# A change to a kernel

A Trainium2 kernel in raw Bass. Each change is traced through the code before it is run; then its result is given, and at the end why.

## The inputs

From the reference program:

~~~python
D_MODEL = 1024
BATCH = 1
SEQ = 512
DEPTH = 2
DEC_BATCH = 1
DEC_SEQ = 32
PAST_LEN = 1024
CHUNK = 64
Q_BLOCK = 128
D_PLE = 256
SB_HEADS = 8
SB_HEAD_DIM = 64
MLA_HEADS = 8
MLA_NOPE = 64
MLA_ROPE = 32
MLA_V = 64
KV_LORA = 128
D_FF = 2816
CONV_W = 3
ROPE_THETA = 10000.0
EPS = 1e-6
SB_W = SB_HEADS * SB_HEAD_DIM
MLA_QW = MLA_HEADS * (MLA_NOPE + MLA_ROPE)
MLA_OW = MLA_HEADS * MLA_V
IN_COLS = 3 * SB_W + MLA_QW + KV_LORA + MLA_ROPE + 2 * D_MODEL
SPLIT_POINTS = (SB_W, 2 * SB_W, 3 * SB_W, 3 * SB_W + MLA_QW, 3 * SB_W + MLA_QW + KV_LORA,
                3 * SB_W + MLA_QW + KV_LORA + MLA_ROPE, 3 * SB_W + MLA_QW + KV_LORA + MLA_ROPE + D_MODEL)
SB_SCALE = SB_HEAD_DIM ** -0.5
MLA_SCALE = (MLA_NOPE + MLA_ROPE) ** -0.5
kernel_name = 'stickbreak_mla_convffn_stream_step'
~~~

The reference program's inputs, by name, type and shape:

~~~text
x_prompt: float32 [1, 512, 1024]
x_sample: float32 [1, 32, 1024]
p_prompt: float32 [2, 1, 512, 256]
p_sample: float32 [2, 1, 32, 256]
cache_sb_k: float32 [2, 1, 1024, 8, 64]
cache_sb_v: float32 [2, 1, 1024, 8, 64]
cache_mla_ckv: float32 [2, 1, 1024, 128]
cache_mla_krope: float32 [2, 1, 1024, 32]
state_ffn_conv: float32 [2, 1, 2, 5632]
w_in: float32 [2, 1024, 4512]
ckv_gain: float32 [2, 128]
w_uk: float32 [2, 128, 8, 64]
w_uv: float32 [2, 128, 8, 64]
w_proj_sb: float32 [2, 512, 1024]
w_proj_mla: float32 [2, 512, 1024]
w_out: float32 [2, 1024, 1024]
g_pre_mix: float32 [2, 1024]
g_post_mix: float32 [2, 1024]
g_pre_ffn: float32 [2, 1024]
g_post_ffn: float32 [2, 1024]
w_up: float32 [2, 1024, 5632]
conv_w: float32 [2, 3, 5632]
conv_b: float32 [2, 5632]
w_down: float32 [2, 2816, 1024]
w_ple_gate: float32 [2, 1024, 1024]
w_ple_proj: float32 [2, 256, 1024]
~~~

## The kernel

This version passes the check below. Parts that the changes do not touch are left out, as marked.

~~~python
from contextlib import ExitStack
import concourse.bass as bass
import numpy as np
from concourse import mybir
F32 = mybir.dt.float32
F32R = mybir.dt.float32r
BF16 = mybir.dt.bfloat16
ALU = mybir.AluOpType
ACT = mybir.ActivationFunctionType
P = 128
DEPTH = 2
D = 1024
KT = D // P
SEQ, DEC, PAST = 512, 32, 1024
T = SEQ + DEC
# ... lines 16 to 19 left out
SH, SD = 8, 64
MH, NOPE, ROPE, MV, LORA = 8, 64, 32, 64, 128
CHUNK = 64
# ... lines 23 to 28 left out
NEG = -1e30
PAIRS = SH // 2
# ... lines 31 to 45 left out
STREAM = [("c", 0), ("kr", 0), ("q", 0), ("k", 0), ("v", 0), ("v", 1), ("q", 1), ("k", 1), ("ukuv", 0), ("qr", 0),
# ... lines 47 to 56 left out
ST_AT = {c: n for n, c in enumerate(STREAM)}
# ... lines 58 to 61 left out
def ring_slot(layer, c):
    return (layer * NST + ST_AT[c]) % SLOTS
# ... lines 64 to 81 left out
def build(nc, x_in, p_in, wstream, vec, kc, vc, cct, cc, krc, consts, trig,
          y_out, k_out, v_out, c_out, kr_out, conv_out):
    top = ExitStack()
    with top:
        def sb(name, shape, dt=F32, stack=top):
# ... lines 87 to 92 left out
        masks = sb("masks", [P, 5, P], BF16)
        epsb = sb("epsb", [P, 1])
        ident_b = masks[:, 0]
# ... lines 96 to 100 left out
            R = sb("R", [P, RW], F32R, shared)
        RF = sb("RF", [P, RW])
        with ExitStack() as shared:
            Ar = sb("Ar", [P, KT * T], F32R, shared)
# ... lines 105 to 113 left out
        k_tail = sb("k_tail", [P, 2, PAIRS, DEC], F32R)
# ... lines 115 to 117 left out
        def carve(buf, off, *dims):
            n = int(np.prod(dims))
            assert off + n <= buf.shape[1], (off, n)
            ap = buf[:, off:off + n]
            if len(dims) == 1:
                return ap
            names = "abcde"[:len(dims)]
            s = {names[i]: dims[i] for i in range(1, len(dims))}
            return ap.rearrange(f"p ({' '.join(names)}) -> p {' '.join(names)}", **s)
        def reg(off, *dims):
            return carve(R, off, *dims)
        o_sb = reg(0, 2, PAIRS, T)
        b = 2 * PAIRS * T
        qk = reg(b, 2, 2, 2, T)
        o_ml = reg(b, 2, PAIRS, T)
# ... lines 133 to 139 left out
        kn = reg(b2, 2, 2, SEQ)
        b3 = b2 + 4 * QB * P
        q_smp = reg(b3 + 2 * PAIRS * P, 2, PAIRS, P)
        vm = reg(b3, 2, 2, QB, P)
        ol_s = reg(b3, 2, 2 * P)
        b4 = b3 + 4 * PAIRS * P
        v_tail = reg(b4, 2, PAIRS, P)
        krT = reg(b4 + 2 * PAIRS * P, 2, T)
        cT = reg(b4 + 2 * PAIRS * P + 2 * T, 2, T)
        b5 = b4 + 2 * PAIRS * P + 4 * T
        qr_smp = reg(b5, 2, 2, P)
        ql_smp = reg(b5 + 4 * P, 2, MH, DEC)
        ctok = reg(b5 + 4 * P + 2 * MH * DEC, 2, P)
        ukuv = reg(b5 + 6 * P + 2 * MH * DEC, 2, CW)
        mixin = reg(b + 2 * PAIRS * T, 2, KT, T)
        g_s = [reg(0, 2, 8, T), reg(16 * T, 2, 8, T)]
# ... lines 156 to 162 stand in the diff
        bt = carve(xf, 0, 2, SW)
        om = carve(xf, 2 * SW, 2, SW + 1)
        o_tok = carve(acc, 0, 2, 2 * P)
        rsum, negmax, top3 = small[:, 0:4], small[:, 4:8], small[:, 8:11]
        cos, sin = mix[:, 0, 0:T], mix[:, 1, 0:T]
        sq = [mix[:, 2, 0:T], mix[:, 3, 0:T]]
        tmp = [mix[:, 4, 0:T], mix[:, 5, 0:T]]
        kraw, vraw = sq
        craw, rope = acc[:, :], tmp
# ... lines 172 to 175 left out
        def gate_at(t):
            i, n = t[1] % 4, t[0] == "gb"
# ... lines 178 to 184 left out
        def z_view(n, w):
            return ps[:, ZB + 2 * (n % 2):ZB + 2 * (n % 2) + 2, 0:w]
# ... lines 187 to 191 left out
            return om[:, n % 2, 0:2 * 513].rearrange("p (r c) -> p r c", r=2)[:, :, 512 + by - w:512 + by]
        def wide(ap):
            return ap.rearrange("p (r c) -> p r c", r=2)
        def at_view(x, qb):
            o = qb * (qb + 1) // 2 * P
            return at[:, x, :, o:o + P * (qb + 1)]
        def backward(ap, n):
            return ap[:, n - 1::-1]
# ... lines 200 to 205 stand in the diff
        units += [("m", t, qb) for t in range(PAIRS) for qb in range(QB)] + [("M", 0, 0), ("M", 1, 0)]
        NU = len(units)
        STEPS = NU + 1
        def start(br, t):
            return units.index((br, t, 0))
        def spread(tiles, quotas):
            quarters, plan = [(t, i) for t in tiles for i in range(4)], []
            for n in quotas:
# ... lines 214 to 217 left out
        FILL = spread([("v", 1), ("q", 1), ("k", 1), ("qr", 0), ("v", 2), ("q", 2), ("k", 2), ("qr", 1), ("v", 3), ("q", 3), ("k", 3),
                       ("qn", 0), ("ga", 0), ("gb", 0), ("qn", 1),
                       ("ga", 1), ("gb", 1), ("qn", 2), ("qn", 3), ("ga", 2), ("gb", 2), ("ga", 3), ("gb", 3)],
# ... lines 221 to 225 left out
        AHEAD = {start(br, t) + d: [("pv" + h + br, t)] for br in "sm" for t in range(PAIRS) for h, d in (("a", 3), ("b", 5))}
# ... lines 227 to 292 left out
        AT = {t: n for n, t in enumerate(PT)}
# ... lines 294 to 301 left out
        ACT_ONLY = {"qr", "rt", "ukt", "sv", "nm", "out", "plep"}
        DVE_ONLY = {"c", "kr", "v", "ga", "gb", "ya", "yb", "upg", "upv"}
# ... lines 304 to 321 left out
        def released(c):
            if c[0] in ("ukuv", "CT", "CR"):
                return "w_lo", ST_AT[c] + 1
# ... lines 325 to 327 left out
        EARLY = [t for s in range(NS) for t, i in fills(s) if i == 3 and t[0] in ("ga", "gb")]
        LATE = [t for s in range(NS, STEPS) for t, i in fills(s) if i == 3 and t[0] in ("ga", "gb")]
        GATES = EARLY + LATE + [t for t in MIXES if t[0] in ("ga", "gb")]
        ROPES = {("kr", 0): 0, ("qr", 0): 1, ("qr", 1): 2}
        names = ("w_hi w_lo p_done act_read dve_read vec_in trig_in act_step dve_step "
                 "sq_done acc_done rstd_done xn_used rt_set c_sq k_scaled xn_hi xn_lo r_mul x_add sq2_done sq2_sum zeroed "
                 "v_st k_raw k_st "
                 "z_done w_done b_done r_done a_done at_tr at_hi at_lo "
                 "ones_set cache_used "
                 "x_st x_back c_hi c_lo c_st rope_done rope_hi rope_lo kr_st "
                 "m_neg e_done p_scaled sig "
                 "mi_raw mi_hi mi_lo conv0 tail_done conv2 gelu_done g_raw g_hi g_lo "
# ... lines 340 to 346 stand in the diff
            block = st.enter_context(nc.Block())
            @block.sync
            def _(sp_):
                first = wstream[0, CHUNK_AT[STREAM[0]]]
                sp_.dma_start(raw[:, 0, 1, 0:CW // 2], first[:, 0:CW // 2]).then_inc(pre["c_in"], 16)
                for k in range(KT):
                    sp_.dma_start(xT[:, k], x_in[k * P:(k + 1) * P]).then_inc(pre[f"x_in{k}"], 16)
                    if k == 0:
                        sp_.dma_start(raw[:, 0, 1, CW // 2:CW], first[:, CW // 2:CW]).then_inc(raw_in[0], 16)
                sp_.dma_start(raw[:, 1, 1], wstream[0, CHUNK_AT[STREAM[1]]]).then_inc(raw_in[1], 16)
                sp_.dma_start(con[:], consts[:, 0:2 * P]).then_inc(pre["con_in"], 16)
                sp_.dma_start(raw[:, 2, 1], wstream[0, CHUNK_AT[STREAM[2]]]).then_inc(raw_in[2], 16)
                sp_.dma_start(late, consts[:, C_MD:C_MD + 4 * P]).then_inc(pre["late_in"], 16)
                sp_.dma_start(mix[:, 0:2, 0:T], trig.rearrange("p (a t) -> p a t", a=2)).then_inc(SS[0]["trig_in"], 16)
                x_dram = y_out.rearrange("(k p) t -> p k t", p=P)
                for layer in range(DEPTH):
# ... lines 363 to 377 left out
                    def load_to(n):
                        while state[0] < n:
                            i = state[0]
                            c, n_raw = STREAM[i], layer * NST + i
                            dst, arrived = raw[:, n_raw % SLOTS, 1, 0:chunk_floats(c)], raw_in[n_raw % SLOTS]
                            if n_raw >= SLOTS:
                                sem, value = released(STREAM[(n_raw - SLOTS) % NST])
                                sp_.wait_ge((S if i >= SLOTS else old)[sem], value)
                            if c[0] == "v":
                                f = slice(c[1] * P, (c[1] + 1) * P)
                                for k in range(KT // 2):
                                    sp_.dma_start(dst[:, 2 * k * P:2 * (k + 1) * P].rearrange("p (k f) -> p k f", f=P),
                                                  wstream[layer, CHUNK_AT[("v", k)]].rearrange("p (k f) -> p k f", k=2)[:, :, f]
                                                  ).then_inc(arrived, 16)
                            elif c[0] == "pp":
                                for i4 in range(KT // 2):
                                    sp_.dma_start(dst[:, i4 * PLE:(i4 + 1) * PLE],
                                                  wstream[layer, CHUNK_AT[("plep", KT // 2 * c[1] + i4)], :, 0:PLE]
                                                  ).then_inc(arrived, 16)
                            else:
                                if c[0] in ("K", "V"):
# ... lines 399 to 404 stand in the diff
                        sp_.wait_ge(S["x_st"], 16)
                    sp_.dma_start(xT[:], x_dram if layer > 0 else x_in.rearrange("(k p) t -> p k t", p=P)).then_inc(S["x_back"], 16)
                    sp_.dma_start(mix[:, 0:2, 0:T], p_in[layer].rearrange("(k p) t -> p k t", p=P)).then_inc(S["p_in"], 16)
                    load_to(ST_AT[("down", len(FFN_PARTS) - 1, 2)])
                    sp_.wait_ge(S["tail_done"], 2 * FT)
                    sp_.dma_start(conv_out[layer], ctail[:]).then_inc(S["conv_st"], 16)
                    if layer < DEPTH - 1:
                        load_to(ST_AT[("pleg", 5)])
                        sp_.wait_ge(S["r_mul"], 2 * KT)
                        sp_.wait_ge(S["xn_lo"], 3 * KT)
                        sp_.dma_start(vv[:], vec[layer + 1]).then_inc(SS[layer + 1]["vec_in"], 16)
                        sp_.dma_start(mix[:, 0:2, 0:T], trig.rearrange("p (a t) -> p a t", a=2)).then_inc(SS[layer + 1]["trig_in"], 16)
                    load_to(NST)
                    sp_.wait_ge(S["conv_st"], 16)
                    if layer == DEPTH - 1:
                        for j in range(KT - 1):
                            sp_.wait_ge(S["dve_read"], dread(("pleg", j)))
                            sp_.dma_start(x_dram[:, j], xT[:, j]).then_inc(pre["y_st"], 16)
                        sp_.wait_ge(pre["y_raw0"], 1)
                        sp_.dma_start(x_dram[:, KT - 1, 0:HT], xT[:, KT - 1, 0:HT]).then_inc(pre["y_st"], 16)
                        sp_.wait_ge(S["dve_read"], dread(("pleg", KT - 1)))
                        sp_.dma_start(x_dram[:, KT - 1, HT:T], xT[:, KT - 1, HT:T]).then_inc(pre["y_st"], 16)
                        sp_.wait_ge(pre["y_st"], 16 * (KT + 1))
            @block.gpsimd
            def _(pool):
                for layer in range(DEPTH):
                    S, old = SS[layer], SS[layer - 1]
                    PINNED = {("ukuv", 0): ukuv, ("CT", 0): ct_s[0], ("CT", 1): ct_s[1], ("CR", 0): cr_s[0], ("CR", 1): cr_s[1]}
                    for c, ch in enumerate(STREAM):
# ... lines 434 to 437 left out
                        if layer == 0 and ch in STREAM[0:2]:
                            if c == 0:
                                pool.wait_ge(pre["c_in"], 16)
# ... lines 441 to 444 left out
                            nc.gpsimd.tensor_copy(dst[:, 0, 0:w], part[:, 0:w]).then_inc(pre["half_hi"], 1)
                            pool.wait_ge(pre["half_hi"], c + 1)
                            nc.gpsimd.tensor_tensor(dst[:, 1, 0:w], part[:, 0:w], dst[:, 0, 0:w].bitcast(F32),
                                                    ALU.subtract).then_inc(pre["half_lo"], 1)
# ... lines 449 to 451 left out
                        if ch == ("CR", 0):
                            pool.wait_ge(S["p_done"], AT[("kv", PAIRS - 1)] + 1)
                        elif ch == ("CR", 1):
                            pool.wait_ge(S["p_done"], AT[("sv", 1)] + 1)
                        elif ch[0] == "CT":
                            pool.wait_ge(S["z_done"], start("m", PAIRS - 1))
                            pool.wait_ge(S["p_done"], AT[("ql", PAIRS - 2)] + 1)
# ... lines 459 to 462 left out
                        if ch == ("q", 0):
                            if layer == 0:
                                pool.wait_ge(pre["added"], KT - 4)
# ... lines 466 to 469 left out
                        fine = c <= ST_AT[("proj", 1)] or c >= ST_AT[("down", len(FFN_PARTS) - 1, 4)]
                        n_hi = 2 if fine and w == CW else 1
                        for i in range(n_hi):
                            f = slice(i * w // n_hi, (i + 1) * w // n_hi)
# ... lines 474 to 477 left out
                        for i in range(n_lo):
                            f = slice(i * w // n_lo, (i + 1) * w // n_lo)
                            ins = nc.gpsimd.tensor_tensor(dst[:, 1, f], part[:, f], dst[:, 0, f].bitcast(F32), ALU.subtract)
                        ins.then_inc(S["w_lo"], 1)
            @block.scalar
            def _(act):
# ... lines 484 to 486 left out
                for k in range(KT):
                    act.wait_ge(pre[f"x_in{k}"], 16)
                    nc.scalar.activation(xn[:, 0, k], xT[:, k], ACT.Copy,
                                         scale=vv[:, V_GPM + k:V_GPM + k + 1]).then_inc(SS[0]["xn_hi"], 1)
                for k in range(KT):
                    nc.scalar.activation(start_sq[k], xT[:, k], ACT.Square).then_inc(pre["squares"], 1)
                act.wait_ge(pre["eps_made"], 1)
                act.wait_ge(pre["summed"], 1)
                nc.scalar.activation(halves(rstd[:]), ps[:, 6:8, 0:HT], ACT.Ln, bias=epsb[:],
                                     scale=1.0 / D).then_inc(pre["logs"], 1)
                act.wait_ge(pre["logs"], 1)
                nc.scalar.activation(rstd[:], rstd[:], ACT.Exp, scale=-0.5).then_inc(pre["roots"], 1)
                x_dram = y_out.rearrange("(k p) t -> p k t", p=P)
                for layer in range(DEPTH):
# ... lines 501 to 556 left out
                    def rope_raw(n, t):
                        z = tile(t)
                        act.wait_ge(S["rope_lo"], n)
                        if n == 1:
                            act.wait_ge(S["kr_st"], 16)
                        ac(halves(rope[0]), z, ACT.Copy).then_inc(S["act_read"], 1)
                    def rope_parts(n):
                        act.wait_ge(S["rope_done"], n + 1)
                        if n == 0:
                            act.dma_start(kr_out[layer], rope[0][0:ROPE]).then_inc(S["kr_st"], 16)
                            ac(krT[:, 0], rope[0], ACT.Copy).then_inc(S["rope_hi"], 1)
                        else:
# ... lines 569 to 575 stand in the diff
                        ac(v_s[:, t[1] % 2, 0], z.rearrange("p (b l) -> p b l", l=P), ACT.Copy)
                        ac(v_tail[0:DEC, 0, t[1]], new, ACT.Copy)
                        ac(vraw[:, 0:SEQ], z, ACT.Copy)
                        ac(vtail[:], new, ACT.Copy).then_inc(S["act_read"], 1)
                        act.wait_ge(S["act_read"], aread(t))
                        act.dma_start(v_out[layer, 0:SEQ, f].rearrange("(b p) f -> p b f", p=P),
                                      vraw[:, 0:SEQ].rearrange("p (b f) -> p b f", f=P)).then_inc(S["v_st"], 16)
# ... lines 583 to 588 stand in the diff
                        ins.then_inc(S["act_read"], 1)
                    def qn_tile(t):
                        z = tile(t)
                        if t[1] >= 2:
                            act.wait_ge(S["z_done"], start("m", t[1] - 1))
                            act.wait_ge(S["p_done"], AT[("ql", t[1] - 2)] + 1)
                        ac(halves(qn[:, t[1] % 2, 0]), z, ACT.Copy).then_inc(S["act_read"], 1)
                    def gate(t):
# ... lines 597 to 618 left out
                    def ot_tile(t):
                        act.wait_ge(S["p_done"], AT[t] + 1)
                        for r in range(2):
                            ins = ac(o_sb[64 * r:64 * r + 64, 0, 2 * t[1]:2 * t[1] + 2, SEQ:T],
# ... lines 623 to 625 left out
                    def evacuate(t, s):
                        if t[0] in ("q", "k"):
                            qk_tile(t)
                        elif t[0] in ("v", "ga", "gb"):
# ... lines 630 to 632 left out
                        elif t[0] == "qr":
# ... lines 634 to 650 left out
                    def sigmoids(s):
                        br, t, qb = units[s]
                        w, i = P * (qb + 1), QB if br == "S" else qb
# ... lines 654 to 657 left out
                        if br == "S":
                            ac(om[:, s % 2, PAST:SW], bank(tail(s))[:, 0:DEC], ACT.Sigmoid, scale=neg)
                            ac(wide(om[:, s % 2, 0:PAST]), z_view(s, 512), ACT.Sigmoid, scale=neg).then_inc(S["w_done"], 1)
                        else:
                            ac(om_view(s, w), z_view(s, w), ACT.Sigmoid, scale=neg).then_inc(S["w_done"], 1)
                        if br == "S":
                            ac(bank(tail(s))[:, 0:DEC], bank(tail(s))[:, 0:DEC], ACT.Sigmoid, scale=pos)
                            ac(z_view(s, 512), z_view(s, 512), ACT.Sigmoid, scale=pos).then_inc(S["b_done"], 1)
                        else:
                            ac(z_view(s, w), z_view(s, w), ACT.Sigmoid, scale=pos).then_inc(S["b_done"], 1)
                    def exponents(s):
                        br, t, qb = units[s]
                        w, i, c = P * (qb + 1), s % 2, QB if br == "M" else qb
                        r_mla = rtok[:, R_MLA, c:c + 1]
                        act.wait_ge(S["m_neg"], s - NS + 1)
                        if br == "M":
                            ac(bank(tail(s))[:, 0:DEC], bank(tail(s))[:, 0:DEC], ACT.Exp, bias=negmax[:, 2 * i:2 * i + 1],
                               scale=r_mla, accum_out=rsum[:, 2 * i + 1:2 * i + 2])
                            ac(z_view(s, 512), z_view(s, 512), ACT.Exp, bias=negmax[:, 2 * i:2 * i + 1],
                               scale=r_mla, accum_out=rsum[:, 2 * i:2 * i + 1]).then_inc(S["e_done"], 1)
                            return
                        for r in range(2):
                            ins = ac(z_view(s, w)[:, r], z_view(s, w)[:, r], ACT.Exp, bias=negmax[:, 2 * i + r:2 * i + r + 1],
                                     scale=r_mla, accum_out=rsum[:, 2 * i + r:2 * i + r + 1])
                        ins.then_inc(S["e_done"], 1)
                    def weights_hi(n):
                        br, t, qb = units[n]
                        act.wait_ge(S["at_tr"], n + 1)
                        if br == "S":
                            act.wait_ge(S["p_done"], AT[("pvbs", 2 * t + 1)] + 1)
                            ac(aT_s[0:DEC, 0, PAST:PAST + P], bank(tail(n))[0:DEC, 0:P], ACT.Copy).then_inc(S["act_read"], 1)
                            ac(wide(aT_s[:, 0, 0:PAST]), z_view(n, 512), ACT.Copy).then_inc(S["at_hi"], 1)
                            return
                        if br == "M":
                            if t == 0:
                                act.wait_ge(S["p_done"], AT[("pvbm", PAIRS - 1)] + 1)
                            ac(pT_s[0:DEC, 0, CB, t * P:(t + 1) * P], bank(tail(n))[0:DEC, 0:P], ACT.Copy).then_inc(S["act_read"], 1)
                            ac(pT_s[:, 0, 0:CB, t * P:(t + 1) * P],
                               z_view(n, 512).rearrange("p r (b q) -> p (r b) q", q=P), ACT.Copy).then_inc(S["at_hi"], 1)
# ... lines 697 to 699 left out
                        elif t > 0 and qb in (0, 2):
                            act.wait_ge(S["p_done"], AT[(("pva" if qb == 0 else "pvb") + br, t - 1)] + 1)
                        ac(at_view(0, qb), z_view(n, P * (qb + 1)), ACT.Copy).then_inc(S["at_hi"], 1)
# ... lines 703 to 780 left out
                    def u_tile(t):
# ... lines 782 to 785 left out
                        ac(e[:, 2 + SEQ:4 + SEQ], vv[:, V_ST + 2 * f:V_ST + 2 * f + 2], ACT.Copy).then_inc(S["act_step"], 1)
# ... lines 787 to 835 left out
                    for j in range(KT):
                        if j == KT - 1 and layer == DEPTH - 1:
                            act.wait_ge(pre["y_done0"], 1)
                            z = ptile(("pleg", j))[:, 0]
                            ac(z, z, ACT.Sigmoid).then_inc(pre["y_gate0"], 1)
# ... lines 841 to 857 left out
                    act.wait_ge(S["v_st"], 32 * PAIRS)
                    act.wait_ge(S["k_st"], 16 * PAIRS)
# ... lines 860 to 862 left out
            def _(dve):
                nc.vector.memset(rstd[:], 0.0)
                nc.vector.memset(epsb[:], EPS).then_inc(pre["eps_made"], 1)
# ... lines 866 to 870 left out
                dve.wait_ge(pre["con_in"], 16)
                nc.vector.tensor_copy(masks[:, 0], ident).then_inc(pre["made"], 1)
                for k in range(3, KT):
                    if k > 3:
                        dve.wait_ge(pre["added"], k - 3)
                    dve.wait_ge(pre["squares"], k + 1)
                    nc.vector.tensor_tensor(acc[:], start_sq[2] if k == 3 else acc[:], start_sq[k],
                                            ALU.add).then_inc(pre["added"], 1)
                dve.wait_ge(pre["late_in"], 16)
                nc.vector.tensor_copy(masks[:, 1:5].rearrange("p a b -> p (a b)"), late).then_inc(pre["made"], 1)
                for layer in range(DEPTH):
# ... lines 882 to 884 left out
                    def link(ins):
                        steps[0] += 1
                        ins.then_inc(S["dve_step"], 1)
                        dve.wait_ge(S["dve_step"], steps[0])
                    def lo(dst, src, hi, sem, scale=1.0):
                        ins = v.scalar_tensor_tensor(dst, src, scale, hi.bitcast(F32), ALU.mult, ALU.subtract)
                        if sem is not None:
                            ins.then_inc(S[sem], 1)
# ... lines 893 to 902 left out
                    if layer == 0:
                        dve.wait_ge(pre["roots"], 1)
                    else:
                        dve.wait_ge(old["rstd_done"], 5)
                    for a in range(QB):
                        ins = v.tensor_copy(sq[1][:, DEC * a:DEC * (a + 1)], rstd[:, SEQ:T])
# ... lines 909 to 918 left out
                    def gate_tile(t):
                        if t == ("gb", 0):
                            dve.wait_ge(S["k_st"], 16 * PAIRS)
                        if t == ("gb", 1):
                            dve.wait_ge(S["v_st"], 32 * PAIRS)
# ... lines 924 to 928 left out
                    def qk_tile(t):
# ... lines 930 to 934 left out
                        if t[0] == "q":
                            for r in range(2):
                                o = DEC * (2 * (n % 2) + r)
                                lo(q_smp[64 * r:64 * r + 64, 1, n, o:o + DEC], z[64 * r:64 * r + 64, 1, HT - DEC:HT],
                                   q_smp[64 * r:64 * r + 64, 0, n, o:o + DEC], None, SB_SCALE)
                            lo(halves(qk[:, n % 2, 0, 1]), z, halves(qk[:, n % 2, 0, 0]), "dve_read", SB_SCALE)
                        else:
                            lo(k_tail[:, 1, n], z[:, 1, HT - DEC:HT], k_tail[:, 0, n], None)
                            lo(halves(qk[:, n % 2, 1, 1]), z, halves(qk[:, n % 2, 1, 0]), "dve_read")
                    def rope_rotate(n, t):
                        if n == 0:
                            times_rstd(halves(rope[0]), t).then_inc(S["dve_read"], 1)
# ... lines 947 to 950 left out
                        link(v.stream_shuffle(rope[1], rope[0], _q_swap()))
                        link(v.tensor_tensor(rope[1], rope[1], sin, ALU.mult))
                        link(v.tensor_tensor(rope[0], rope[0], cos, ALU.mult))
                        v.tensor_tensor(rope[0], rope[0], rope[1], ALU.add).then_inc(S["rope_done"], 1)
                    def rope_low(n):
                        dve.wait_ge(S["rope_hi"], n + 1)
                        if n == 0:
                            lo(krT[:, 1], rope[0], krT[:, 0], "rope_lo")
                        else:
                            for a in range(4):
# ... lines 961 to 967 stand in the diff
                        lo(v_tail[0:DEC, 1, t[1]], bank(t, 1)[0:DEC, 0:P], v_tail[0:DEC, 0, t[1]], "dve_read")
                    def pv_tile(t):
                        dve.wait_ge(S["act_read"], aread(t))
                        o, q = (o_sb if t[0][3] == "s" else o_ml), slice(0, SEQ // 2) if t[0][2] == "a" else slice(SEQ // 2, SEQ)
                        for r in range(2):
                            lo(o[64 * r:64 * r + 64, 1, t[1], q], bank(t)[64 * r:64 * r + 64, 256 * r:256 * r + 256],
                               o[64 * r:64 * r + 64, 0, t[1], q], "dve_read" if r else None)
                    def qn_tile(t):
                        dve.wait_ge(S["act_read"], aread(t))
                        lo(halves(qn[:, t[1] % 2, 1]), ptile(t), halves(qn[:, t[1] % 2, 0]), "dve_read")
                    def kv_tile(t):
                        dve.wait_ge(S["act_read"], aread(t))
                        lo(kn[:, t[1] % 2, 1], bank(t), kn[:, t[1] % 2, 0], None)
                        lo(vm[:, t[1] % 2, 1], bank(t, 1).rearrange("p (b l) -> p b l", l=P), vm[:, t[1] % 2, 0], "dve_read")
                    def ql_tile(t):
                        dve.wait_ge(S["act_read"], aread(t))
                        lo(ql_smp[:, 1, 2 * t[1]:2 * t[1] + 2], both(t, DEC),
                           ql_smp[:, 0, 2 * t[1]:2 * t[1] + 2], "dve_read")
                    def ct_tile(t):
                        dve.wait_ge(S["act_read"], aread(t))
                        lo(ctok[0:DEC, 1], bank(t)[0:DEC, 0:P], ctok[0:DEC, 0], "dve_read")
                    def ot_tile(t):
                        dve.wait_ge(S["act_read"], aread(t))
                        for r in range(2):
                            lo(o_sb[64 * r:64 * r + 64, 1, 2 * t[1]:2 * t[1] + 2, SEQ:T],
                               bank(t)[64 * r:64 * r + 64, 0:3 * P].rearrange("p (t c) -> p t c", t=2)[:, :, DEC * r:DEC * r + DEC],
                               o_sb[64 * r:64 * r + 64, 0, 2 * t[1]:2 * t[1] + 2, SEQ:T], "dve_read" if r else None)
                    def evacuate(t):
# ... lines 996 to 999 left out
                        elif t[0] in ("ga", "gb"):
# ... lines 1001 to 1003 left out
                        elif t[0] == "qr":
# ... lines 1005 to 1017 left out
                    def suffixes(s):
                        br, t, qb = units[s]
                        w = P * (qb + 1)
# ... lines 1021 to 1028 left out
                    def products(s):
                        br, t, qb = units[s]
                        w = P * (qb + 1)
# ... lines 1032 to 1035 left out
                        if br == "S":
                            v.tensor_tensor(bt[:, s % 2, PAST:SW], bank(tail(s))[:, 0:DEC], om[:, s % 2, PAST + 1:SW + 1], ALU.mult)
                            v.tensor_tensor(wide(bt[:, s % 2, 0:PAST]), z_view(s, 512), wide(om[:, s % 2, 1:PAST + 1]),
# ... lines 1039 to 1047 left out
                        v.tensor_tensor(bt_view(s, w), z_view(s, w), om_view(s, w, 1), ALU.mult).then_inc(S["a_done"], 1)
                    def maxima(s):
                        br, t, qb = units[s]
                        i = s % 2
                        dve.wait_ge(S["z_done"], s + 1)
                        if br == "M":
                            v.reduce_max(top3[:, 2:3], bank(tail(s))[:, 0:DEC], mybir.AxisListType.X)
                            link(v.reduce_max(top3[:, 0:2], z_view(s, 512), mybir.AxisListType.X))
                            link(v.reduce_max(negmax[:, 2 * i:2 * i + 1], top3[:, 0:3], mybir.AxisListType.X))
# ... lines 1057 to 1062 stand in the diff
                    def normalise(s):
                        br, t, qb = units[s]
                        i, w = s % 2, P * (qb + 1)
                        dve.wait_ge(S["e_done"], s - NS + 1)
                        dve.wait_ge(S["at_tr"], s - 1)
                        if br == "M":
                            link(v.tensor_tensor(rsum[:, 2 * i:2 * i + 1], rsum[:, 2 * i:2 * i + 1], rsum[:, 2 * i + 1:2 * i + 2], ALU.add))
                            link(v.reciprocal(rsum[:, 2 * i:2 * i + 1], rsum[:, 2 * i:2 * i + 1]))
                            v.tensor_scalar(bt[:, i, PAST:SW], bank(tail(s))[:, 0:DEC], rsum[:, 2 * i:2 * i + 1], None, ALU.mult)
                            v.tensor_scalar(wide(bt[:, i, 0:PAST]), z_view(s, 512), rsum[:, 2 * i:2 * i + 1], None,
                                            ALU.mult).then_inc(S["p_scaled"], 1)
                            return
                        link(v.reciprocal(rsum[:, 2 * i:2 * i + 2], rsum[:, 2 * i:2 * i + 2]))
                        for r in range(2):
                            ins = v.tensor_scalar(pr_view(s, w)[:, r], z_view(s, w)[:, r], rsum[:, 2 * i + r:2 * i + r + 1], None, ALU.mult)
                        ins.then_inc(S["p_scaled"], 1)
                    def weights_lo(n):
                        br, t, qb = units[n]
                        if br == "S":
                            dve.wait_ge(S["act_read"], aread(tail(n)))
                            lo(aT_s[0:DEC, 1, PAST:PAST + P], bank(tail(n))[0:DEC, 0:P], aT_s[0:DEC, 0, PAST:PAST + P], "dve_read")
                            dve.wait_ge(S["at_hi"], n + 1)
                            lo(wide(aT_s[:, 1, 0:PAST]), z_view(n, 512), wide(aT_s[:, 0, 0:PAST]), "at_lo")
                        elif br == "M":
                            q = slice(t * P, (t + 1) * P)
                            dve.wait_ge(S["act_read"], aread(tail(n)))
                            lo(pT_s[0:DEC, 1, CB, q], bank(tail(n))[0:DEC, 0:P], pT_s[0:DEC, 0, CB, q], "dve_read")
                            dve.wait_ge(S["at_hi"], n + 1)
                            lo(pT_s[:, 1, 0:CB, q], z_view(n, 512).rearrange("p r (b q) -> p (r b) q", q=P), pT_s[:, 0, 0:CB, q], "at_lo")
                        else:
                            dve.wait_ge(S["at_hi"], n + 1)
                            lo(at_view(1, qb), z_view(n, P * (qb + 1)), at_view(0, qb), "at_lo")
# ... lines 1095 to 1103 left out
                    lo(cT[:, 1], craw, cT[:, 0], "c_lo")
# ... lines 1105 to 1110 left out
                    for s in range(STEPS):
# ... lines 1112 to 1127 left out
                        for t, i in fills(s - 1) if s > 0 else []:
                            if t[0] == "qr" and i == 3:
# ... lines 1130 to 1135 left out
                    def gated_b(j):
                        t = ("yb", j)
                        dve.wait_ge(S["sig"], GATES.index(("gb", j)) + 1)
                        dve.wait_ge(S["p_done"], AT[t] + 1)
                        v.tensor_tensor(halves(tmp[1]), ptile(t), halves(gate_at(("gb", j))), ALU.mult).then_inc(S["dve_read"], 1)
# ... lines 1141 to 1145 left out
                        lo(mixin[:, 1, j], tmp[0], mixin[:, 0, j], "mi_lo")
                    gated_a(0)
                    dve.wait_ge(S["act_read"], aread(("ol", 0)))
                    lo(ol_s[:, 1], bank(("ol", 0))[:, 0:2 * P], ol_s[:, 0], "dve_read")
                    dve.wait_ge(S["act_read"], aread(("uvs", 0)))
                    z = bank(("uvs", 0))
                    for r in range(2):
                        lo(o_ml[64 * r:64 * r + 64, 1, :, SEQ:T],
                           z[64 * r:64 * r + 64, 0:MH * DEC]
                           .rearrange("p (t c) -> p t c", t=PAIRS)[:, :, DEC * r:DEC * r + DEC],
                           o_ml[64 * r:64 * r + 64, 0, :, SEQ:T], "dve_read" if r else None)
# ... lines 1157 to 1192 left out
                    def u_tile(t):
# ... lines 1194 to 1201 left out
                        v.tensor_tensor(e[:, 4 + SEQ:4 + T], z[:, 1, SEQ - HT:HT], rstd[:, SEQ:T], ALU.mult).then_inc(S["dve_read"], 1)
# ... lines 1203 to 1245 left out
                    for j in range(KT):
                        z, gate, out = ptile(("pleg", j)), halves(ple[:, j]), halves(xT[:, j])
                        if j == KT - 1 and layer == DEPTH - 1:
                            dve.wait_ge(pre["y_gate0"], 1)
                            link(v.tensor_tensor(z[:, 0], z[:, 0], gate[:, 0], ALU.mult))
                            v.tensor_tensor(out[:, 0], z[:, 0], out[:, 0], ALU.add).then_inc(pre["y_raw0"], 1)
# ... lines 1252 to 1263 left out
            def _(pe):
                pe.wait_ge(pre["eps_made"], 1)
                for k in range(KT):
                    pe.matmul(ps[:, 6, 0:HT], rstd[:, 0:P], rstd[:, 0:HT], start=True, stop=True, skip_group_check=True)
                for layer in range(DEPTH):
                    S, old = SS[layer], SS[layer - 1]
                    PARTS = ((0, 0), (0, 1), (1, 0))
                    def banks_free(t):
# ... lines 1272 to 1275 left out
                        elif t == ("k", 0):
                            pe.wait_ge(pre["logs"], 1)
# ... lines 1278 to 1283 left out
                    def project(t, chunk, rhs, nk, k0=0, ready=None, ks=None, used=None):
                        ks = range(nk) if ks is None else ks
                        if ks[0] == 0:
                            banks_free(t)
                            if layer == 0 and chunk in STREAM[0:2]:
                                pe.wait_ge(pre["half_lo"], ST_AT[chunk] + 1)
                            else:
                                pe.wait_ge(S["w_lo"], ST_AT[chunk] + 1)
                        elif layer == 0 and chunk in STREAM[0:2]:
                            pe.wait_ge(S["w_lo"], ST_AT[chunk] + 1)
# ... lines 1294 to 1321 left out
                    def together(tiles, ready, extra=None, late=None, lag=0):
                        def step(t, k):
                            w, z = wsp[:, ring_slot(layer, t)], ptile(t)
                            if k == 0:
                                banks_free(t)
                                pe.wait_ge(S["w_lo"], ST_AT[t] + 1)
                            for x, y in PARTS:
                                for h in range(2):
                                    mm = pe.matmul(z[:, h], w[:, x, k * P:(k + 1) * P], xn[:, y, k, h * HT:(h + 1) * HT],
                                                   start=(k == 0 and (x, y) == (0, 0)), stop=(k == KT - 1 and x == 1),
                                                   skip_group_check=True)
# ... lines 1333 to 1351 left out
                    def sb_scores(n):
                        br, t, qb = units[n]
# ... lines 1354 to 1365 left out
                        for r in range(2):
                            mm = pe.matmul(ps[:, ZB + 2 * (n % 2) + r, qb * P:w], masks[:, 1], ident_b, start=False, stop=True,
                                           skip_group_check=True)
                        mm.then_inc(S["z_done"], 1)
                    def sample_scores(n, g):
                        pe.wait_ge(S["dve_read"], dread(("k", 2 * g + 1)))
                        for p in range(2):
                            k = wsp[:, ring_slot(layer, ("K", 2 * g + p))]
                            pe.wait_ge(S["w_lo"], ST_AT[("K", 2 * g + p)] + 1)
                            for hb in range(2):
                                for i, (x, y) in enumerate(PARTS):
                                    mm = pe.matmul(ps[:, ZB + 2 * (n % 2) + hb], q_smp[:, x, 2 * g + p], k[:, y, hb * 512:(hb + 1) * 512],
                                                   start=(p == 0 and i == 0), stop=(p == 1 and i == 2), skip_group_check=True)
# ... lines 1379 to 1381 left out
                        for p in range(2):
                            for i, (x, y) in enumerate(PARTS):
                                pe.matmul(z, q_smp[:, x, 2 * g + p], k_tail[:, y, 2 * g + p], start=(p == 0 and i == 0), stop=False)
                        pe.matmul(z, masks[:, 4], ident_b[:, P - DEC:P], start=False, stop=True).then_inc(S["z_done"], 1)
                    def turn(n):
                        br, t, qb = units[n]
# ... lines 1388 to 1398 left out
                        w = P * (qb + 1)
                        x = bt_view(n, w) if br == "s" else pr_view(n, w)
                        for r in range(2):
                            for kb in range(qb + 1):
                                mm = pe.transpose(ps[:, ZB + 2 * (n % 2) + r, kb * P:(kb + 1) * P], x[:, r, kb * P:(kb + 1) * P], ident)
                        mm.then_inc(S["at_tr"], 1)
                    def sample_values(t):
# ... lines 1406 to 1408 left out
                        for kb in range(CB + 1):
                            for i, (x, y) in enumerate(PARTS):
# ... lines 1411 to 1416 left out
                                if kb % QB == 0 and i == 0:
                                    pe.wait_ge(S["w_lo"], ST_AT[c] + 1)
# ... lines 1419 to 1424 left out
                    def pv(t):
# ... lines 1426 to 1433 left out
                        for kb in range(blocks):
                            for i, (x, y) in enumerate(PARTS):
# ... lines 1436 to 1443 left out
                    def v_turn(t):
                        banks_free(t)
                        pe.wait_ge(S["dve_read"], dread(("v", t[1])))
                        for i in range(QB + 1):
                            cols, n = (slice(i * P, (i + 1) * P), P) if i < QB else (slice(SEQ, T), DEC)
                            mm = pe.transpose(bank(t, i // QB)[0:n, (i % QB) * P:(i % QB + 1) * P], vraw[:, cols], ident)
                        mm.then_inc(S["p_done"], 1)
                    def kv_tile(t):
                        banks_free(t)
                        p = slice(t[1] * P, (t[1] + 1) * P)
                        if t[1] == 0:
                            pe.wait_ge(S["w_lo"], ST_AT[("ukuv", 0)] + 1)
                            pe.wait_ge(S["act_read"], aread(("ukt", 0)))
                            pe.wait_ge(S["c_lo"], 1)
                        for i, (x, y) in enumerate(PARTS):
                            pe.matmul(bank(t), ukT[:, x, p], cT[:, y, 0:SEQ], start=(i == 0), stop=(i == 2))
                        for kb in range(QB):
                            for i, (x, y) in enumerate(PARTS):
# ... lines 1462 to 1464 left out
                    def ql_tile(t):
                        banks_free(t)
                        pe.wait_ge(S["dve_read"], dread(("qn", t[1])))
                        for i, (x, y) in enumerate(PARTS):
                            for r in range(2):
                                mm = pe.matmul(bank(t, r)[:, 0:DEC], ukuv[64 * r:64 * r + 64, x, t[1] * P:(t[1] + 1) * P],
                                               qn[64 * r:64 * r + 64, t[1] % 2, y, SEQ:T], start=(i == 0), stop=(i == 2),
                                               skip_group_check=True)
                        mm.then_inc(S["p_done"], 1)
                    def ml_scores(n):
                        br, t, qb = units[n]
                        w, z = P * (qb + 1), z_view(n, P * (qb + 1))
                        pe.wait_ge(S["at_lo"], n - 1)
                        if br == "M":
# ... lines 1479 to 1498 stand in the diff
                            pe.wait_ge(S["dve_read"], dread(("ql", PAIRS - 1)))
                            pe.wait_ge(S["w_lo"], ST_AT[("CT", 1)] + 1)
                        for c in (0, 1, 2):
                            if c == 2:
                                banks_free(tail(n))
                            z = ps[:, ZB + 2 * (n % 2) + c] if c < 2 else bank(tail(n))[:, 0:DEC]
                            for i, (x, y) in enumerate(PARTS):
                                pe.matmul(z, ql_smp[:, x, 4 * g:4 * g + 4], ct_s[c][:, y] if c < 2 else cT[:, y, SEQ:T],
                                          start=(i == 0), stop=False, skip_group_check=True)
                            for i, (x, y) in enumerate(PARTS):
                                mm = pe.matmul(z, qr_smp[:, x, g], cr_s[c][:, y] if c < 2 else krT[:, y, SEQ:T],
                                               start=False, stop=(i == 2), skip_group_check=True)
                        mm.then_inc(S["z_done"], 1)
                    def uk_turn(t):
                        banks_free(t)
                        pe.wait_ge(S["w_lo"], ST_AT[("ukuv", 0)] + 1)
                        for x in range(2):
                            for p in range(PAIRS):
                                mm = pe.transpose(bank(t, x)[:, p * P:(p + 1) * P], ukuv[:, x, p * P:(p + 1) * P].bitcast(F32), ident)
                        mm.then_inc(S["p_done"], 1)
                    def ct_turn(t):
                        banks_free(t)
                        pe.wait_ge(S["dve_read"], dread(("cn", 0)))
                        pe.transpose(bank(t)[0:DEC, 0:P], craw[:, SEQ:T], ident).then_inc(S["p_done"], 1)
# ... lines 1523 to 1537 left out
                    if layer == 0:
                        project(("c", 0), ("c", 0), xn, KT, ready=("xn_lo", 0), ks=range(0, 4))
                        project(("c", 0), ("c", 0), xn, KT, ready=("xn_lo", 0), ks=range(4, KT))
                        pe.wait_ge(pre["con_in"], 16)
                        for k in range(2):
                            pe.wait_ge(pre["squares"], k + 1)
                            for h in range(2):
                                pe.matmul(ps[:, 6 + h, 0:HT], ones, start_sq[k][:, h * HT:(h + 1) * HT], start=(k == 0), stop=False,
                                          skip_group_check=True)
                        project(("kr", 0), ("kr", 0), xn, KT, ks=range(0, 4))
                        project(("kr", 0), ("kr", 0), xn, KT, ks=range(4, KT))
                        pe.wait_ge(pre["added"], KT - 3)
                        for h in range(2):
                            mm = pe.matmul(ps[:, 6 + h, 0:HT], ones, acc[:, h * HT:(h + 1) * HT], start=False, stop=True,
                                           skip_group_check=True)
                        mm.then_inc(pre["summed"], 1)
# ... lines 1554 to 1561 left out
                    if layer == 0:
                        pe.wait_ge(pre["made"], 2)
# ... lines 1564 to 1590 left out
                    project(("ya", 0), ("proj", 0), o_sb, PAIRS)
                    banks_free(("ol", 0))
                    pe.wait_ge(S["at_lo"], NU)
                    pe.wait_ge(S["w_lo"], ST_AT[("CC", 0)] + 1)
                    c_tok, z = wsp[:, ring_slot(layer, ("CC", 0))], bank(("ol", 0))[:, 0:2 * P]
                    for kb in range(CB):
                        for x, y in PARTS:
# ... lines 1598 to 1628 left out
                    def square_sum(j):
                        z = ptile(("nm", 2))
                        pe.wait_ge(S["sq2_done"], j + 1)
                        for h in range(2):
                            mm = pe.matmul(z[:, h], ones, sq[j % 2][:, h * HT:(h + 1) * HT], start=(j == 0), stop=(j == KT - 1),
                                           skip_group_check=True)
# ... lines 1635 to 1654 left out
                    if layer == DEPTH - 1:
                        t = ("pleg", KT - 1)
                        banks_free(t)
                        pe.wait_ge(S["w_lo"], ST_AT[t] + 1)
                        w, z = wsp[:, ring_slot(layer, t)], ptile(t)
                        for h in range(2):
# ... lines 1661 to 1664 left out
                            mm.then_inc(S["p_done"] if h else pre["y_done0"], 1)
# ... lines 1666 to 1767 left out
    for name, shape in outs.items():
# ... lines 1769 to 1778 left out
    for lo, hi in ((0, SEQ), (SEQ, T)):
# ... lines 1780 to 1784 left out
~~~

## The check

Each version is built for the chip and then run in the instruction-level simulator with its race detector on. The run must end, and the outputs must be finite and agree with the reference within bounds. A version can fail by a data race, a semaphore race, a deadlock, NaN or inf, wrong values, a read of memory that it has not written, or a refusal by the build. The simulator fills memory that was never written with NaN and refuses most reads of bytes that still belong to an earlier tile. The race detector takes semaphore waits and drains, with what follows from them, as order. Queue order serves between TensorE's matmuls and transposes, except in the row-tile case below; on another engine it does not order a compute instruction's write after an earlier compute instruction's read, whatever the distance. It also counts as data races, when nothing orders them, two engines on one PSUM bank and 32-partition quadrant, reads included; two matmuls from different row tiles of one tiling mode into one bank and quadrant; and two Pool instructions in which different Q7 cores both read or both write the same 16 partitions, the cores being counted from each operand's start partition. A wait on an engine's compute instruction covers its earlier compute instructions. Most reads of SBUF or PSUM bytes last written under another tensor's name are refused, padding included.

## Change 1, to the kernel above

~~~diff
--- before.py
+++ after.py
@@ -156,7 +156,8 @@
         p_s = reg(32 * T, 2, 2, T)
         ple = carve(RF, 36 * T, KT, T)
         qn = carve(Ar, 0, 2, 2, T)
-        qr = carve(Ar, 4 * T, 2, 2, T)
+        qr = carve(Ar, 4 * T, PAIRS, SEQ)
+        qr_raw = o_sb[:, :, 2:4, 0:SEQ]
         ct_s = [carve(Ar, 0, 2, PAST // 2), reg(b2, 2, PAST // 2)]
         cr_s = [ukT, reg(b4, 2, PAST // 2)]
         SW = PAST + DEC
@@ -200,6 +201,7 @@
         late = RF[:, 0:4 * P]
         start_sq = [A[:, j * T:(j + 1) * T] for j in range(KT)]
         R_POS, R_NEG, R_MLA, R_MAX = range(4)
+        QR_MOVES = 16 * 8
         units = [("s", t, qb) for t in (0, 1) for qb in range(QB)] + [("S", 0, 0)]
         units += [("s", t, qb) for t in (2, 3) for qb in range(QB)] + [("S", 1, 0)]
         NS = len(units)
@@ -340,7 +342,7 @@
                  "p_in p_hi p_lo conv_st").split()
         with ExitStack() as st:
             pre = {n: st.enter_context(nc.semaphore(n)) for n in
-                   ("con_in", "late_in", *(f"x_in{k}" for k in range(KT)), "c_in", "half_hi", "half_lo", "y_done0", "y_gate0", "y_raw0", "made", "eps_made", "squares", "added", "summed", "logs", "roots",
+                   ("con_in", "late_in", *(f"x_in{k}" for k in range(KT)), "c_in", "half_hi", "half_lo", "y_done0", "y_gate0", "y_raw0", "qr_in", "made", "eps_made", "squares", "added", "summed", "logs", "roots",
                     "y_st")}
             SS = [{n: st.enter_context(nc.semaphore(f"{n}_{l}")) for n in names} for l in range(DEPTH)]
             raw_in = [st.enter_context(nc.semaphore(f"raw_in{i}")) for i in range(SLOTS)]
@@ -399,6 +401,13 @@
                                     dst = dst.rearrange("p (b n) -> p b n", b=CB if c[0] == "K" else CB // 2)
                                 sp_.dma_start(dst, source(c)).then_inc(arrived, 16)
                             state[0] += 1
+                    load_to(ST_AT[("gb", 0)])
+                    sp_.wait_ge(S["rope_lo"], 3)
+                    for e in range(2):
+                        for r in range(2):
+                            for x in range(2):
+                                sp_.dma_start(qr[64 * r + 32 * x:64 * r + 32 * x + 32, e:PAIRS:2],
+                                              qr_raw[64 * e + 32 * r:64 * e + 32 * r + 32, x]).then_inc(pre["qr_in"], 16)
                     load_to(ST_AT[("out", 3)])
                     sp_.wait_ge(S["mi_raw"], KT)
                     if layer > 0:
@@ -569,7 +578,7 @@
                             for a in range(4):
                                 ac(qr_smp[32 * a:32 * a + 32, 0, n - 1, DEC * a:DEC * a + DEC],
                                    rope[0][32 * a:32 * a + 32, SEQ:T], ACT.Copy)
-                            ac(qr[:, 0, n - 1], rope[0], ACT.Copy).then_inc(S["rope_hi"], 1)
+                            ac(qr_raw[:, 0, n - 1], rope[0][:, 0:SEQ], ACT.Copy).then_inc(S["rope_hi"], 1)
                     def vt_tile(t):
                         act.wait_ge(S["p_done"], AT[t] + 1)
                         z, new, f = bank(t), bank(t, 1)[0:DEC, 0:P], slice(t[1] * P, (t[1] + 1) * P)
@@ -583,6 +592,8 @@
                         act.dma_start(v_out[layer, SEQ:T, f], vtail[:]).then_inc(S["v_st"], 16)
                     def pv_tile(t):
                         act.wait_ge(S["p_done"], AT[t] + 1)
+                        if t[0] == "pvas" and t[1] == 2:
+                            act.wait_ge(pre["qr_in"], QR_MOVES * (layer + 1))
                         o, q = (o_sb if t[0][3] == "s" else o_ml), slice(0, SEQ // 2) if t[0][2] == "a" else slice(SEQ // 2, SEQ)
                         for r in range(2):
                             ins = ac(o[64 * r:64 * r + 64, 0, t[1], q], bank(t)[64 * r:64 * r + 64, 256 * r:256 * r + 256], ACT.Copy)
@@ -961,7 +972,7 @@
                                 lo(qr_smp[32 * a:32 * a + 32, 1, n - 1, DEC * a:DEC * a + DEC],
                                    rope[0][32 * a:32 * a + 32, SEQ:T],
                                    qr_smp[32 * a:32 * a + 32, 0, n - 1, DEC * a:DEC * a + DEC], None)
-                            lo(qr[:, 1, n - 1], rope[0], qr[:, 0, n - 1], "rope_lo")
+                            lo(qr_raw[:, 1, n - 1], rope[0][:, 0:SEQ], qr_raw[:, 0, n - 1], "rope_lo")
                     def vt_tile(t):
                         dve.wait_ge(S["act_read"], aread(t))
                         lo(v_s[:, t[1] % 2, 1], bank(t).rearrange("p (b l) -> p b l", l=P), v_s[:, t[1] % 2, 0], None)
@@ -1057,6 +1068,7 @@
                             n = slice(2 * i, 2 * i + 1)
                         else:
                             n = slice(2 * i, 2 * i + 2)
+                            link(v.memset(z_view(s, P * (qb + 1))[0:CHUNK, :, P * qb + CHUNK:P * (qb + 1)], NEG))
                             link(v.reduce_max(negmax[:, n], z_view(s, P * (qb + 1)), mybir.AxisListType.X))
                         c = QB if br == "M" else qb
                         v.tensor_scalar(negmax[:, n], negmax[:, n], rtok[:, R_MAX, c:c + 1], None, ALU.mult).then_inc(S["m_neg"], 1)
@@ -1479,20 +1491,18 @@
                             latent_scores(n, t)
                             return
                         if n == NS:
-                            pe.wait_ge(S["rope_lo"], 3)
+                            pe.wait_ge(pre["qr_in"], QR_MOVES * (layer + 1))
                         if qb == 0:
                             pe.wait_ge(S["dve_read"], max(dread(("kv", t)), dread(("qn", t))))
                         for i, (x, y) in enumerate(PARTS):
                             for r in range(2):
                                 pe.matmul(z[:, r], qn[64 * r:64 * r + 64, t % 2, x, qb * P:(qb + 1) * P],
                                           kn[64 * r:64 * r + 64, t % 2, y, 0:w], start=(i == 0), stop=False, skip_group_check=True)
-                        for i, (x, y) in enumerate(PARTS):
+                        for y in range(2):
                             for r in range(2):
-                                a = 64 * (t % 2) + 32 * r
-                                pe.matmul(z[:, r], qr[a:a + 32, x, t // 2, qb * P:(qb + 1) * P], krT[a:a + 32, y, 0:w],
-                                          start=False, stop=False, tile_position=(a, 0), skip_group_check=True)
-                        for r in range(2):
-                            mm = pe.matmul(z[:, r, qb * P:w], ident_b, masks[:, 2], start=False, stop=True, skip_group_check=True)
+                                a = slice(64 * r, 64 * r + (32 if y else 64))
+                                mm = pe.matmul(z[:, r], qr[a, t, qb * P:(qb + 1) * P], krT[a, y, 0:w],
+                                               start=False, stop=(y == 1), tile_position=(64 * r, 0), skip_group_check=True)
                         mm.then_inc(S["z_done"], 1)
                     def latent_scores(n, g):
                         if g == 0:
~~~

### Trace

1. Hunks in order.
 - Layout: `qr` becomes `carve(Ar, 4 * T, PAIRS, SEQ)`, 2048 columns of Ar in place of 2176. `qr_raw = o_sb[:, :, 2:4, 0:SEQ]` is new, in R.
 - Constant: `QR_MOVES = 16 * 8` = 128.
 - Semaphore: `qr_in` joins `pre`.
 - SP: `load_to(ST_AT[("gb", 0)])`, a wait on `rope_lo` 3, then eight DMAs from `qr_raw` to `qr`.
 - ACT `rope_parts`: the hi part goes to `qr_raw`, 512 columns.
 - ACT `pv_tile`: waits on `qr_in` before `pvas` 2.
 - DVE `rope_low`: the lo part goes to `qr_raw`.
 - DVE `maxima`: a linked memset of NEG into PSUM for the "m" units.
 - PE `ml_scores`: waits on `qr_in`, uses stacked K = 64 and K = 32 matmuls, and drops the mask matmul.

2. Index map of the moves. The old code read tile t // 2 at partition 64*(t%2)+32*r. With e = t % 2, source partitions 64e+32r..+31 hold tiles g = 0, 1, meaning t = e and t = e+2. The destination `qr[64r+32x:..., e:PAIRS:2]` names exactly t = e, e+2. First trip e=0, r=0, x=0: source 0..31 goes to partitions 0..31, t = 0, 2. Middle trip e=1, r=0, x=0: source 64..95 goes to 0..31, t = 1, 3. Last trip e=r=x=1: source 96..127 goes to 96..127, t = 1, 3. Both sides are [32, 2, 512]. All 128 partitions and all four t are written, so no byte of `qr` is left unwritten for the scores.

3. Arithmetic of the stacked product. For y = 0, rows 64r..64r+63 hold hi then lo of q against `krT[a, 0]`. The old code used `krT[a:a + 32]` at all four bases for any head, so krT repeats every 32 partitions. That gives hi·hi + lo·hi. For y = 1, 32 rows give hi·lo. These are the three PARTS, so the sum is unchanged.

4. Do the row tiles collide? r = 0 and r = 1 write different banks, `z[:, 0]` and `z[:, 1]`. Within one bank the sequence is the nope matmuls at row 64r with K = 64, then K = 64 at the same row tile, then K = 32 at position 64r. No two different row tiles of one mode meet in one bank. `stop=(y == 1)` falls on each bank's last matmul, and `z_done` rides on the last issued one. The Trainium skill (tensor engine page) says matmuls start and complete in program order, so the increment covers both banks.

5. The mask. The removed lines added `masks[:, 2]` to the diagonal block. The memset overwrites rows 0..63, columns 64..127 of that block, for both r. `maxima` waits `z_done` s+1 first, and `link` waits on the memset before the reduce. ACT's `exponents` waits `m_neg`, raised later on DVE. The write is 4-byte PSUM data on VectorE, which is legal. Whether `masks[:, 2]` is exactly a 64-row chunk mask depends on the constants, which are left out; the name CHUNK = 64 agrees with it, but the printed lines do not decide it.

6. Bytes under `qr_raw`. They are R columns 2T+0..511, 3T+0..511, and the same at 6T and 7T. `late` is RF columns 0..511, which lies inside t = 0, so it is not touched. The next owners are the `pv` tiles of "s" for t = 2, 3. Could ACT overwrite before the moves have read? `if t[0] == "pvas" and t[1] == 2:` waits for `QR_MOVES * (layer + 1)`; the printed AHEAD schedule places `pvb` 2 and both halves of t = 3 afterwards, and DVE's low half waits on ACT's `act_read`. That write is ordered.

7. Counts. Eight DMAs times 16 make 128 in layer 0 and 256 after layer 1. PE waits the same totals at n == NS. Each wait asks for the full sum of its layer, so no partial count can pass. SP waits `rope_lo` 3; DVE raises it after `rope_hi`, so both hi and lo sources are complete. Layer 1's moves sit behind that layer's own rope results, long after the layer 0 reads of `qr`. Start squares 4..7 under A were consumed by DVE before `rope_lo`.

8. Could the SP wait close a cycle? SP first loads every chunk before `("gb", 0)`. FILL lists `("qr", 1)` ahead of `("gb", 0)`, so its chunk would be among them if STREAM keeps that order; those STREAM lines are left out. No cycle is visible.

9. Legality of the DMA operands. The issue is `sp_.dma_start(qr[...], qr_raw[...])`, on SP, hence HWDGE. `qr` is carved from `Ar = sb("Ar", [P, KT * T], F32R, shared)`, and `qr_raw` from `R = sb("R", [P, RW], F32R, shared)`. Both access patterns are F32R, with no bitcast. Does equal dtype make this a plain copy? The Trainium skill, DMA page, answers directly: a cast during DMA is SWDGE only, and a float32r source is read as float32, so a float32r destination always casts. It adds that this split is enforced at build time. The source counts as fp32, the destination as fp32r, and the queue is SP. That is a casting DMA on an engine that may not cast.

10. Does the rest of the kernel use such a destination on SP? `krT`, `k_tail` and `o_sb`, three of the F32R buffers, are written by ACT and DVE. Weights land in `raw` and reach the ring through a GpSimd copy and subtract; `raw`'s declaration is left out. The visible stores to DRAM use buffers such as `vraw` and `rope[0]`, which lie in `mix`, declared in unseen lines. Nothing printed shows an F32R destination accepted from SP.

11. Weighing. Index map, counts, bank use and overwrite order hold on the printed lines. The mask constant and the stream order remain partly unseen. The F32R destination of the eight SP DMAs is met while the kernel is being built, before any race or value could show, and is certain on every schedule. The forecast is a refusal by the build at the first `qr` move.

Verdict before the run: the build refuses it (chance of passing: 14 in 100).

### Result

The version was refused by the build.

~~~text
ValueError: only gpsimd can initiate dmas that cast (dtypes that differ, or float32r to float32r), but attempted to cast in_=AP(tensor=SBTensorHandle(name='R', shape=VecI64([128, 24448]), dtype=dt.float32r, base_partition=0, manual_sbuf_range=None, manual_base_name=None, donated_from=None), offset=1088, ap=[[24448, 32], [544, 2], [1, 512]], const_val=None, runtime_checks=(), dep_tracking_offset=None) to out=AP(tensor=SBTensorHandle(name='Ar', shape=VecI64([128, 4352]), dtype=dt.float32r, base_partition=0, manual_sbuf_range=None, manual_base_name=None, donated_from=None), offset=2176, ap=[[4352, 32], [1024, 2], [1, 512]], const_val=None, runtime_checks=(), dep_tracking_offset=None)
  line 1780, in kernel: build(nc, *args)
  line 350, in build: @block.sync
  line 409, in _: sp_.dma_start(qr[64 * r + 32 * x:64 * r + 32 * x + 32, e:PAIRS:2],
~~~

## Trying a fix

Step 9 found it: the refused move at line 409 reads `R` and writes `Ar`, both float32r, a cast outside gpsimd. All eight moves share it. They need the Pool queue, issued before `("qn", 0)`, with `rope_lo` 3 and `qr_in` kept.

~~~diff
--- before.py
+++ after.py
@@ -402,11 +402,4 @@
                                 sp_.dma_start(dst, source(c)).then_inc(arrived, 16)
                             state[0] += 1
-                    load_to(ST_AT[("gb", 0)])
-                    sp_.wait_ge(S["rope_lo"], 3)
-                    for e in range(2):
-                        for r in range(2):
-                            for x in range(2):
-                                sp_.dma_start(qr[64 * r + 32 * x:64 * r + 32 * x + 32, e:PAIRS:2],
-                                              qr_raw[64 * e + 32 * r:64 * e + 32 * r + 32, x]).then_inc(pre["qr_in"], 16)
                     load_to(ST_AT[("out", 3)])
                     sp_.wait_ge(S["mi_raw"], KT)
@@ -441,4 +434,11 @@
                     PINNED = {("ukuv", 0): ukuv, ("CT", 0): ct_s[0], ("CT", 1): ct_s[1], ("CR", 0): cr_s[0], ("CR", 1): cr_s[1]}
                     for c, ch in enumerate(STREAM):
+                        if ch == ("qn", 0):
+                            pool.wait_ge(S["rope_lo"], 3)
+                            for e in range(2):
+                                for r in range(2):
+                                    for x in range(2):
+                                        pool.dma_start(qr[64 * r + 32 * x:64 * r + 32 * x + 32, e:PAIRS:2],
+                                                       qr_raw[64 * e + 32 * r:64 * e + 32 * r + 32, x]).then_inc(pre["qr_in"], 16)
                         w = chunk_floats(ch)
                         dst = PINNED[ch] if ch in PINNED else wsp[:, ring_slot(layer, ch)]
~~~

Pool may issue the cast, and the destination stays float32r for the matmuls. Sources, destinations and the total of 128 a layer are unchanged. The new risk is a cycle: Pool now stops before `("qn", 0)` until `rope_lo` 3, while ACT holds `pvas` 2 for the moves. `FILL` puts `("qr", 1)` four tiles ahead of `("qn", 0)`, so a cycle is unlikely, but part of `STREAM` is left out. A hidden race or mask fault also remains possible. Chance of passing: 62 in 100.

The patched version passed the check.

The run confirms that Pool may issue the moves and that no cycle forms under the check; the patched version was not run on a chip. The fault is cured. Given up is Pool's weight splitting during the wait for `rope_lo` 3. The place rests on left-out `STREAM` lines. "They need the Pool queue" is too strong: the message refuses SP only a cast.

## Why change 1 failed

The deciding rule stands in the build's message and on the Trainium skill's DMA page: a float32r destination makes the DMA a cast, whatever the source, and a cast belongs to the gpsimd queue. Before the change no DMA wrote `qr`: ACT wrote its hi part and DVE its lo part, each through a compute instruction, so the rule for DMAs did not apply to these lines.

On a chip. The build refuses this version, so no program exists and nothing reaches a chip.

The trace in hindsight. The forecast was right. Step 9 decided it. Step 10 supports it with what is printed, and leaves `raw` open.

Steps 5 and 8 rested on left-out lines, the mask constants and `STREAM`. The refusal alone settles neither doubt. The patched version keeps the memset, so its pass settles the mask for this check's inputs. It drops SP's `load_to(ST_AT[("gb", 0)])` and moves the wait on `rope_lo` to Pool, so its pass does not show whether the wait on SP would have closed a cycle. The index map and the counts of 128 and 256 recount correctly and are kept.

To carry over. When a change adds a DMA whose destination is float32r, check the issuing engine: the DMA counts as a cast, even from a float32r source, and is refused outside gpsimd. By the Trainium skill's DMA page a float32r destination always casts, since a float32r source is read as float32.
